# A change to a kernel

A Trainium2 kernel in raw Bass. Each change is traced through the code before it is run; then its result is given, and at the end why.

## The inputs

From the reference program:

~~~python
D_MODEL = 1024
BATCH = 1
SEQ = 512
DEPTH = 2
GRID_W = 64
CTX_LEN = 256
N_MIXERS = 2
N_FNET_LAYERS = (DEPTH + 1) // 2
N_RWKV_LAYERS = DEPTH // 2
N_VRES_LAYERS = N_RWKV_LAYERS - 1
FNET_GROUPS = 4
FNET_GROUP_DIM = D_MODEL // FNET_GROUPS
HEAD_SIZE = 64
N_HEADS = D_MODEL // HEAD_SIZE
D_DECAY_LORA = 64
D_AAA_LORA = 64
D_MV_LORA = 32
D_GATE_LORA = 128
N_DIRS = 2
N_EXPERTS = 16
D_EXPERT = 1024
CAPACITY_FACTOR = 2
NORM_EPS = 1e-6
LNX_EPS = 64e-5
HEAD_DIM = 64
N_GROUP_HEADS = 4
GROUP_WIDTH = N_GROUP_HEADS * HEAD_DIM
MIX_WIDTH = 4 * GROUP_WIDTH
MLA_Q_RANK = 256
MLA_KV_RANK = 128
MLA_NOPE = 64
MLA_ROPE = 32
MLA_V = 64
SWA_KV_HEADS = 2
SWA_WINDOW = 128
IDX_HEADS = 8
IDX_DIM = 32
DSA_TOPK = 256
FOX_HEADS = 4
D_FF = 4 * D_MODEL
ROPE_THETA = 10000.0
Q_BLOCK = 128
EPS = 1e-6
IN_WIDTH = sum(IN_SPLITS)
_drawn_inputs = setup_inputs
def setup_inputs(seed=0):
    out = dict(first_inputs(seed))
    for name, value in second_inputs(seed + 1).items():
        if name != "x":
            out[name + "_2"] = value
    return out
def setup_inputs(seed=0):
    import zlib
    import numpy as np
    out = dict(_drawn_inputs(seed))
    spreads = {}
    factors = {'ada_b': 3.033,
     'fnet_bo': 7.535,
     'rw_w1': 3.38,
     'rw_w2': 3.361,
     'rw_lnx_b': 8.0,
     'mla_q_norm_2': 8.0,
     'mla_kv_norm_2': 5.794,
     'swa_sinks_2': 8.0,
     'fox_b_f_2': 3.88}
    for name, (base, spread) in spreads.items():
        noise = np.random.default_rng([zlib.crc32(name.encode()), seed]).standard_normal(out[name].shape)
        drawn = base * np.exp(spread * noise) if base else spread * noise
        out[name] = __import__('jax').numpy.asarray(drawn.astype(out[name].dtype))
    for name, factor in factors.items():
        out[name] = (out[name] * factor).astype(out[name].dtype)
    return out
~~~

## The kernel

This version passes the check below. Parts that the changes do not touch are left out, as marked.

~~~python
# ... lines 1 to 6 stand in the diff
KT = D // 128
NX, NC = 512, 256
NE = 16
CAPX, CAPC = 2 * NX // NE, 2 * NC // NE
FILL = CAPX + CAPC
HALF = 512
# ... lines 13 to 17 left out
CH, GC = 64, 4
NCH, NCX = (NX + NC) // CH, NX // CH
# ... lines 20 to 26 left out
for _name, _w in [("c", 16), ("ada_b", 96), ("norm_g", 32), ("fnet_bo", 8), ("final_g", 8), ("mix", 48),
                  ("rwp", 81), ("router", 256), ("layer2", 54), ("final2", 8)]:
# ... lines 29 to 33 left out
for _name, _w in [("ident", 128), ("ones", 128), ("headones", 128), ("iota_row", CAPX), ("rows", 6),
                  ("chunk", 780), ("level", 12 * CH), ("strict", 2 * CH), ("incl", 2 * CH),
                   ("eye2", CH)]:
# ... lines 37 to 41 left out
for _name, _w in [("cos64", 512), ("sin64", 512), ("cos32", 512), ("sin32", 512), ("rot64", 128), ("rot32", 128),
                  ("causal", 896), ("hide", 256), ("upto", 896)]:
# ... lines 44 to 48 left out
for _name, _w in [("C", 2 * 129), ("S", 2 * 128), ("cx", 2 * 257), ("cc", 129), ("sx", 2 * 255), ("sc", 127), ("alt", 386), ("w128", 1024)]:
# ... lines 50 to 57 left out
}
RK_PE, RK_DVE, RK_ACT, RK_POOL = [], [], [], []
for _d in range(2):
    _a = 1 - _d
# ... lines 62 to 73 stand in the diff
    RK_PE += [("bk", _a, 2), ("am", _a, 2), ("ar", _d, 2), ("bc", _d, 2), ("y", _d, 2)]
    RK_DVE += [("pp",)] if _d else []
# ... lines 76 to 118 stand in the diff
        RK_FREE[_name] = {_b: [(_e, _s, _was - _before) for _e, _s in _steps] for _b in RK_READ[_name] if _b in _last
                          for _was, _steps in [_last[_b]]}
        for _b, _steps in RK_READ[_name].items():
            _last[_b] = (_before, _steps)
# ... lines 123 to 125 left out
ATTENTION = [(_v, _i) for _v in VARIANTS for _i in range(NX // 128)]
# ... lines 127 to 146 left out
for _u in range(len(ATTENTION)):
    _more = _u + 1 < len(ATTENTION)
# ... lines 149 to 155 left out
TURNED = ["cqi0", "cqi1", "cki", "akr", "bk", "bq0", "qr0", "qr1", "bq1", "cq0", "cq1", "ck0", "ck1"]
AT_BANK, AT_FREE = {}, {}
_read = {}
for _j, _name in enumerate(AT_PE):
    _k = _name[0]
    _b = {"L": _name[-1], "T": 4 + _name[-1] % 2 if _k == "T" else 0, "A": 6, "OT": 7}.get(_k, _j % 8)
    _by = {"L": ("act", "exp"), "T": ("act", "pt"), "A": ("dve", "ev"), "OT": ("act", "ot"), "rot": ("dve", "r")}.get(_k, ("act", _k)) + _name[1:]
    if _k == "x" and _name[1] in TURNED:
        _by = ("dve", "u") + _name[1:]
    if _name in (("uq", 2), ("uq", 3)):
        _by = ("dve", "u", TURNED[4 + _name[1]])
    if _k == "ss":
        _by = ("act", "root")
# ... lines 169 to 174 left out
    def next(self, *name):
        at = place_in(self.order, name)
        n, self.last = at - self.last, at
        assert n > 0, name
        return n
    def one(self, *name):
        n = self.next(*name)
        assert n == 1, name
        return n
# ... lines 184 to 206 left out
EX_BANK = {
# ... lines 208 to 232 left out
        self.bank, self.width = 0, 8
# ... lines 234 to 237 left out
    def next(self, name):
        self.t[name].n += 1
        return self.t[name].at()
    def first_bank(self):
        self.bank = 0
# ... lines 243 to 279 left out
def build(nc, slabs_d, vecs_d, tabs1_d, tabs2_d, aux_d, lora_d, x_d, ctx_d, out_d, kv_d):
# ... lines 281 to 284 left out
    stack = ExitStack()
    with stack:
        def sb(name, shape):
            return stack.enter_context(nc.sbuf_tensor(name, shape, f32))
        def sem(name):
            return stack.enter_context(nc.semaphore(name))
        ring = [sb(f"ring{s}", [128, KT, HALF]) for s in range(RING)]
        resx, resc = sb("resx", [128, KT, NX]), sb("resc", [128, KT, NC])
        hx, hc = sb("hx", [128, KT, NX]), sb("hc", [128, KT, NC])
        vecs, tabs1 = sb("vecs_sb", [128, NVEC]), sb("tabs1_sb", [128, NTAB1])
        mod = sb("mod", [128, 2, 6, KT, 2])
        mods = mod[:, :, :, :, :].rearrange("p l j k c -> p (l j k) c")
# ... lines 297 to 303 stand in the diff
        kv_staged, kv_stored, k_loaded, v_loaded, g_loaded = (sem(n) for n in ("kv_staged", "kv_stored", "k_loaded", "v_loaded", "g_loaded"))
        ex_filled, ex_drained, ex_drained_act = (sem(n) for n in ("ex_filled", "ex_drained", "ex_drained_act"))
        norm_dve, norm_act, norm_pe, norm_pool = (sem(n) for n in ("norm_dve", "norm_act", "norm_pe", "norm_pool"))
# ... lines 307 to 313 left out
        class K:
            wrong = set()
            banks = P
# ... lines 317 to 369 left out
        aff = aff_wide[:, :, 0:NE]
# ... lines 371 to 386 left out
        index = stack.enter_context(nc.sbuf_tensor("index", [128, 2], mybir.dt.uint32))
# ... lines 388 to 419 left out
        sqs, o = cut(work, o, NX), o + NX
# ... lines 421 to 424 left out
        lnx, o = cut(work, o, 2), o + 2
# ... lines 426 to 429 left out
        NT, MT = [], []
# ... lines 431 to 433 left out
        T = MT
        bd, o = cut(work, o, 768), o + 768
        kd, o = cut(work, o, 768), o + 768
# ... lines 437 to 439 left out
        Ex, o = cut(work, o, NX), o + NX
        XX, o = cut(work, o, 2, NCH, CH), o + 2 * 768
        NL, o = cut(work, o, NCH, CH), o + 768
        WU, o = cut(work, o, NCH, 2 * CH), o + 2 * 768
        Vt, o = cut(work, o, NCH, CH), o + 768
        kn, o = cut(work, o, 768), o + 768
        ksum, o = cut(work, o, NX), o + NX
        ksr, o = cut(work, o, NX), o + NX
        bonus, o = cut(work, o, NX), o + NX
        assert o <= rw0 + 2 * KT * 768 + 3 * 768, o
        X, XT = XX[:, 0, :, :], XX[:, 1, :, :]
# ... lines 451 to 460 left out
        ar = [cut(ring_b, at, NCH, 2 * CH) for at in (0, 1536)]
        E3 = ring_b[:, 3072:3840]
        Z = [Zs[:, d * CH:(d + 1) * CH] for d in range(2)]
        ETd, ETa = ([ETs[:, (2 * q + d) * NCH:(2 * q + d + 1) * NCH] for d in range(2)] for q in range(2))
        At, Bc, Rt = [], [], []
# ... lines 466 to 469 left out
        eye2 = tab("eye2")
# ... lines 471 to 531 left out
        OT = hx
# ... lines 533 to 575 left out
        CHUNKED = "p (c n) -> p c n"
        def rk_done(engine, p, *name):
            order = {"pe": RK_PE, "dve": RK_DVE, "act": RK_ACT, "pool": RK_POOL}[engine]
            return {"pe": rk_pe, "dve": rk_dve, "act": rk_act, "pool": rk_pool}[engine], rk_count(order, p, name)
        def rk_bank(*name):
            return P[list(RK_READ[name])[0]]
        block = stack.enter_context(nc.Block())
        @block.sync
        def _(sp):
# ... lines 585 to 597 left out
            def experts(l, first, apart):
                ahead = RING if l == 0 else 2 * RING
                others = {1: ("act", "g0"), 3: ("dve", "hid0"), 5: ("act", "g1"), 7: ("dve", "hid1"), 10: ("dve", "ys0"), 11: ("dve", "ys1")}
                def pair(i, last=False):
                    by_pe = 0
                    for q in range(12):
                        if q in others:
                            engine, step = others[q]
# ... lines 606 to 667 left out
        def _(pe):
# ... lines 669 to 723 left out
            def late_slab(n):
                pe.wait_ge(slab_loaded[me.slot()], me.landed())
                w = me.next_slab()
                bank, q = (P[5], n) if n < 4 else (P[6], n - 4) if n < 6 else (P[5], n - 6) if n < 10 else (P[4], n - 10)
# ... lines 728 to 822 left out
            def moe(l, ctx):
# ... lines 824 to 889 left out
                with me.loop("expert_ctx" if ctx else "expert", NE // 2) as i:
                    def bank(name):
                        b, engine, step, before = EX_BANK[ctx][name]
# ... lines 893 to 1040 left out
                    if k < KT - 1:
                        m.then_inc(mix_used, 1)
                if what != "r":
                    pe.drain().then_inc(slab_used, 1)
# ... lines 1045 to 1060 stand in the diff
                    if last:
                        pe.wait_ge(*rk_done(engine, p + last[0], *order[last[1] - 1]))
                pe.sem_inc(pe_steps)
                return [P[b] for b in RK_READ[name]]
            def chunks(b):
                return range(GC * b, GC * b + GC)
            def first_levels(p, d, *groups):
                for b in groups:
# ... lines 1069 to 1071 left out
                    m.then_inc(rk_pe, rk.one("x0", d, b))
            def turned_values(p):
                pe.wait_ge(v_loaded, p * 16 + 16)
                for h, cc in enumerate((range(0, 8), range(8, NCH))):
# ... lines 1076 to 1078 left out
                    m.then_inc(rk_pe, rk.one("vt", h))
            def lora_products(p, d):
                if d == 0:
                    pe.wait_ge(k_loaded, p * 32 + 64)
                for h, (at, n) in enumerate(((NC, NX), (0, NC))):
                    outw, outa = banks(p, "pre", d, h)
                    pe.matmul(outw[:, 0:n], wa2[two[d], 0:128], HW[two[d], at:at + n], start=True, stop=True)
                    pe.matmul(outa[:, 0:n], wa2[two[1 - d], 128:256], HA[two[1 - d], at:at + n], start=True, stop=True).then_inc(rk_pe, rk.next("pre", d, h))
            def key_sums(p):
                for h, (at, n) in enumerate(((0, NC), (NC, NX))):
                    out, = banks(p, "kn", h, after=[("act", 0, "kq")])
                    mm(out[:, 0:n], headones, kn[:, at:at + n], 0, 1).then_inc(rk_pe, rk.next("kn", h))
            def head_sums(p, name, x, engine, step):
                out, = banks(p, name, after=[(engine, 0) + step])
                mm(out[:, :], headones, x, 0, 1).then_inc(rk_pe, rk.next(name))
            def gate_product(p):
                pe.wait_ge(g_loaded, p * 16 + 16)
                out, = banks(p, "gate", after=[("act", 0, "var")])
                mm(out[:, :], g2p, HG, 0, 1).then_inc(rk_pe, rk.next("gate"))
            def values_in(p, d):
                for b in range(3):
                    out, = banks(p, "mv", d, b, after=[("act", 0, "vt", 1), ("dve", 1 - d, "mt", d, b)])
# ... lines 1101 to 1127 stand in the diff
                for name, src in (("sb", bd), ("sk", kd)):
                    out, = banks(p, name, d, b, after=[("dve", 0, "kds", d)])
                    for q, c in enumerate(chunks(b)):
                        m = heads2(out[:, q * 128:q * 128 + n], src[:, c * CH:(c + 1) * CH], ar[d][:, c, 0:n])
                    m.then_inc(rk_pe, rk.next(name, d, b))
            def turned_keys(p, d, b):
                out, = banks(p, "bk", d, b)
                for q, c in enumerate(chunks(b)):
                    for h, src in enumerate((bd, kd)):
                        m = turn2(out[:, q * 128 + h * CH:q * 128 + (h + 1) * CH], src[:, c * CH:(c + 1) * CH])
                m.then_inc(rk_pe, rk.next("bk", d, b))
                out, = banks(p, "am", d, b)
                for q, c in enumerate(chunks(b)):
# ... lines 1141 to 1147 stand in the diff
            def chunk_matrices(p, d, b):
                out, = banks(p, "ar", d, b, after=[("act", 0, "wu", d, b)] + [("pool", 1 - d, "qm", d, b)] * (b > 0))
                for q, c in enumerate(chunks(b)):
                    m = heads2(out[:, q * 128:q * 128 + CH], WU[:, c, 0:CH], BK[d][:, c, 0:CH])
                    if b:
                        m = heads2(out[:, q * 128 + CH:(q + 1) * 128], WU[:, c, 0:CH], QB[d][:, c - GC, :])
                m.then_inc(rk_pe, rk.one("ar", d, b))
# ... lines 1155 to 1158 left out
                m.then_inc(rk_pe, rk.one("bc", d, b))
                if b:
                    out, = banks(p, "y", d, b)
                    for q, c in enumerate(chunks(b)):
                        heads2(out[:, q * CH:(q + 1) * CH], WU[:, c, CH:128], QB[d][:, c - GC, :], 0, 2)
                        m = heads2(out[:, q * CH:(q + 1) * CH], Vt[:, c, :], QK[d][:, c - GC, :], 1, 2)
                    m.then_inc(rk_pe, rk.one("y", d, b))
            lora_products(-1, 0)
            key_sums(-1)
            for b in range(3):
# ... lines 1169 to 1174 stand in the diff
                    if d == 0:
                        turned_values(p)
                    first_levels(p, d, 0)
                    lora_products(p, a)
                    first_levels(p, d, 1, 2)
# ... lines 1180 to 1196 stand in the diff
                    scores(p, a, 1)
                    inverse_times(p, d, 1)
                    inverse_times(p, d, 2)
                    if d == 0:
                        head_sums(p, "mean", Y, "dve", ("yf", 1))
# ... lines 1202 to 1208 left out
            pe.wait_ge(*rk_done("dve", KT - 1, *RK_DVE[-1]))
            pe.wait_ge(*rk_done("act", KT - 1, *RK_ACT[-1]))
# ... lines 1211 to 1215 left out
            pe.wait_ge(*rk_done("dve", KT, "res"))
# ... lines 1217 to 1235 left out
            with me.loop("layer", 2) as l:
# ... lines 1237 to 1268 left out
                def logits(u, pair):
# ... lines 1270 to 1272 left out
                    outs = []
# ... lines 1274 to 1295 left out
                def times_values(u, h):
# ... lines 1297 to 1300 left out
                    vt, vc = values(v, h)
# ... lines 1302 to 1479 left out
        def _(act):
# ... lines 1481 to 1600 left out
            ONE = lambda z, n=GC: z.rearrange(CHUNKED, c=n)
            def copied(p, dst, src, *name):
                act.wait_ge(*rk_done("pe", p, *({"nt": "sb"}.get(name[0], name[0]),) + name[1:]))
                act.activation(dst, src, ACT.Copy).then_inc(rk_act, rk.next(*name))
# ... lines 1605 to 1607 left out
            def squared_keys(p):
                act.wait_ge(k_loaded, p * 32 + 64)
                act.activation(kn, ktile, ACT.Square, scale=pp[:, 4:5]).then_inc(rk_act, rk.next("kq"))
            def sigmoids(p, d):
                act.wait_ge(*(rk_done("dve", p, "pp") if d == 0 else rk_done("dve", p - 1, "kds", 0)))
                for h, (names, lo, hi) in enumerate(((("pw", "pa"), GC, NCH), (("pwc", "pac"), 0, GC))):
                    n = (hi - lo) * CH
                    act.wait_ge(*rk_done("pe", p, "pre", d, h))
                    bw, ba = (P[b] for b in RK_READ["pre", d, h])
                    act.activation(lw65[:, lo:hi, 1:65], bw[:, 0:n].rearrange(CHUNKED, c=hi - lo), ACT.Sigmoid, bias=pp[:, d:d + 1]).then_inc(rk_act, rk.next(names[0], d))
                    act.activation(bd[:, lo * CH:hi * CH], ba[:, 0:n], ACT.Sigmoid, bias=pp[:, 2 + d:3 + d]).then_inc(rk_act, rk.next(names[1], d))
                act.wait_ge(*rk_done("act", p, "pac", d))
                act.activation(kd, bd, ACT.Identity, bias=pp[:, 9:10], scale=pp[:, 5:6]).then_inc(rk_act, rk.next("ka", d))
            def logs(p, dst, bank, bias, scale, *name):
                act.wait_ge(*rk_done("pe", p, *name))
                act.activation(dst, bank, ACT.Ln, bias=bias, scale=scale).then_inc(rk_act, rk.next(*name))
            def key_logs(p):
                logs(p, kn[:, 0:NC], rk_bank("kn", 0)[:, 0:NC], eps[:, 0:1], 1.0, "kn", 0)
                logs(p, kn[:, NC:768], rk_bank("kn", 1)[:, :], eps[:, 0:1], 1.0, "kn", 1)
            def key_roots(p):
                act.wait_ge(*rk_done("act", p, "kn", 1))
                act.activation(kn, kn, ACT.Exp, scale=-0.5).then_inc(rk_act, rk.next("kr"))
            def variance_logs(p):
                logs(p, sqs, rk_bank("var")[:, :], eps[:, 1:2], 1.0 / CH, "var")
            def variance_roots(p):
                act.wait_ge(*rk_done("act", p, "var"))
                act.activation(sqs, sqs, ACT.Exp, scale=-0.5).then_inc(rk_act, rk.next("rs"))
            def squares(p):
                act.wait_ge(*rk_done("dve", p, "cen"))
                act.activation(sqs, Yc, ACT.Square).then_inc(rk_act, rk.next("sq"))
            def affine(p):
                act.wait_ge(*rk_done("dve", p, "yn"))
                act.activation(Yc, Yc, ACT.Identity, bias=lnx[:, 1:2], scale=lnx[:, 0:1]).then_inc(rk_act, rk.next("aff"))
            def decays(p, d):
                act.wait_ge(*rk_done("dve", p, "scan", d))
# ... lines 1643 to 1646 left out
                act.activation(E3.rearrange(CHUNKED, c=NCH), incl, ACT.Exp, scale=-DECAY).then_inc(rk_act, rk.next("exps", d))
            def score_copy(p, d, b):
                if b:
                    act.wait_ge(*rk_done("pe", p, "sb", d, b))
                    act.activation(QB[d][:, GC * b - GC:GC * b, :], ONE(rk_bank("sb", d, b)[:, :])[:, :, CH:128], ACT.Copy)
                copied(p, NT[d][:, GC * b:GC * b + GC, :], ONE(rk_bank("sb", d, b)[:, :])[:, :, 0:CH], "nt", d, b)
            def key_copies(p, d, b):
                copied(p, BK[d][:, GC * b:GC * b + GC, :], ONE(rk_bank("bk", d, b)[:, :]), "bk", d, b)
# ... lines 1655 to 1660 stand in the diff
            key_roots(-1)
            decays(-1, 0)
            for b in range(3):
                score_copy(-1, 0, b)
                key_copies(-1, 0, b)
            assert rk.rest() == 0
            for p in range(KT):
                for d in range(2):
                    a = 1 - d
                    if d == 0:
                        turned_values(p)
                    sigmoids(p, a)
                    if d == 1:
                        squared_keys(p)
                    for b in range(3):
# ... lines 1676 to 1682 stand in the diff
                            key_roots(p)
                            variance_roots(p)
                        if l == 2:
                            decays(p, a)
                        if l == 3 and d == 1:
                            affine(p)
# ... lines 1689 to 1714 left out
            with me.loop("layer", 2) as l:
# ... lines 1716 to 1720 left out
                def copied(dst, src, *name, scale=1.0):
                    act.wait_ge(*at_done("pe", l, *name))
                    act.activation(dst, src, ACT.Copy, scale=scale).then_inc(at_act, ak.one(*name))
# ... lines 1724 to 1831 left out
        def _(v):
# ... lines 1833 to 1845 left out
            def bc(x, *shape):
                return x.to_broadcast(list(shape))
# ... lines 1848 to 1934 left out
            def moe(l, ctx):
# ... lines 1936 to 1957 left out
                af, am = aff[:, 0:tiles, :], amax[:, 0:tiles]
# ... lines 1959 to 2109 left out
            def r_of(slot):
                return Rx[:, bass.ds(slot, 1), :].rearrange("p a b -> p (a b)")
            def parameters(p):
# ... lines 2113 to 2116 left out
                v.tensor_scalar(column(9), column(5), -1.0, 1.0, ALU.mult, ALU.add).then_inc(rk_dve, rk.next("pp"))
            def totals(p, d):
                v.wait_ge(*rk_done("act", p - 1 if d == 0 else p, "exps", d))
                v.tensor_copy(ETd[d], ETa[d]).then_inc(rk_dve, rk.one("et", d))
            def first_levels(p, d):
                for b in range(3):
                    v.wait_ge(*rk_done("pe", p, "x0", d, b))
# ... lines 2124 to 2136 stand in the diff
                    c = CHAIN[d][j]
                    v.scalar_tensor_tensor(Z[d], rk_bank("z", d, j)[:, 0:CH], ETd[d][:, c:c + 1], Bc[d][:, c, :], ALU.mult, ALU.add).then_inc(rk_dve, rk.next("z", d, j))
                else:
                    v.tensor_tensor(Y, Y, P[7][:, :], ALU.add).then_inc(rk_dve, rk.next("yf", d))
            def scan(p, d):
                v.wait_ge(*rk_done("act", p, "pac", d))
# ... lines 2143 to 2146 left out
                m.then_inc(rk_dve, rk.next("scan", d))
            def normed_keys(p):
                v.wait_ge(*rk_done("act", p, "kr"))
                v.scalar_tensor_tensor(kn, ktile, column(4), kn, ALU.mult, ALU.mult).then_inc(rk_dve, rk.next("kkn"))
            def raw_keys(p, d):
                v.wait_ge(*rk_done("act", p, "ka", d))
# ... lines 2153 to 2171 stand in the diff
                cs_, xb = slice(GC * b, GC * b + GC), slice(GC * b - GC, GC * b)
                incl_d = bc(tab("incl")[:, d * CH:(d + 1) * CH].unsqueeze(1), 128, GC, CH)
                v.wait_ge(*rk_done("pe", p, "sk", d, b))
                p3 = rk_bank("sk", d, b)[:, :].rearrange(CHUNKED, c=GC)
                if b:
                    v.tensor_tensor(QK[d][:, xb, :], p3[:, :, CH:128], incl_d, ALU.mult)
                v.tensor_tensor(MT[d][:, cs_, :], p3[:, :, 0:CH], bc(tab("strict")[:, d * CH:(d + 1) * CH].unsqueeze(1), 128, GC, CH), ALU.mult).then_inc(rk_dve, rk.next("mt", d, b))
            def centred(p):
                v.wait_ge(*rk_done("pe", p, "mean"))
                v.scalar_tensor_tensor(Yc, rk_bank("mean")[:, :], -1.0 / CH, Y, ALU.mult, ALU.add).then_inc(rk_dve, rk.next("cen"))
            def normed(p):
                v.wait_ge(*rk_done("act", p, "rs"))
                v.tensor_tensor(Yc, Yc, sqs, ALU.mult).then_inc(rk_dve, rk.next("yn"))
            def with_bonus(p):
                v.wait_ge(*rk_done("act", p, "aff"))
                v.tensor_tensor(Yc, Yc, bonus, ALU.add).then_inc(rk_dve, rk.next("res1"))
            def gated(p):
                v.wait_ge(*rk_done("pe", p, "gate"))
                v.wait_ge(*rk_done("dve", p, "res1"))
                v.tensor_tensor(r_of(p), Yc, rk_bank("gate")[:, :], ALU.mult).then_inc(rk_dve, rk.next("res"))
            def bonuses(p):
                v.wait_ge(*rk_done("pe", p, "bonus"))
                v.tensor_tensor(bonus, rk_bank("bonus")[:, :], vtile[:, NC:768], ALU.mult).then_inc(rk_dve, rk.one("bonus"))
            def chunk_matrices(p, d, b):
                cs_, xb = slice(GC * b, GC * b + GC), slice(GC * b - GC, GC * b)
# ... lines 2197 to 2200 left out
                v.tensor_tensor(At[d][:, cs_, :], p3[:, :, 0:CH], bc(eye2.unsqueeze(1), 128, GC, CH), ALU.add).then_inc(rk_dve, rk.one("ar", d, b))
                v.wait_ge(*rk_done("pe", p, "bc", d, b))
                p3 = rk_bank("bc", d, b)[:, 0:256].rearrange(CHUNKED, c=GC)
                v.tensor_tensor(Bc[d][:, cs_, :], p3, bc(ETd[d][:, cs_].unsqueeze(2), 128, GC, CH), ALU.mult).then_inc(rk_dve, rk.one("bc", d, b))
                if b:
# ... lines 2206 to 2208 left out
                    if d == 0:
                        v.tensor_copy(y, p2).then_inc(rk_dve, rk.one("y", d, b))
                    else:
                        v.tensor_tensor(y, y, p2, ALU.add).then_inc(rk_dve, rk.one("y", d, b))
            def first_state(p, d):
                v.wait_ge(*rk_done("dve", p, "bc", d, 2))
                v.tensor_copy(Z[d], Bc[d][:, CHAIN[d][0], :]).then_inc(rk_dve, rk.one("zi", d))
# ... lines 2216 to 2219 left out
            v.memset(eps[:, 1:2], 64e-5)
            v.drain()
            parameters(-1)
# ... lines 2223 to 2229 stand in the diff
            v.drain().then_inc(rk_dve, rk.rest())
            for p in range(KT):
                for d in range(2):
                    a = 1 - d
                    if d == 1:
# ... lines 2235 to 2267 stand in the diff
                    masked_scores(p, a, 2)
                    chunk_matrices(p, d, 1)
                    chunk_matrices(p, d, 2)
# ... lines 2271 to 2487 left out
        def _(pool):
# ... lines 2489 to 2528 left out
            def masked_scores(p, d, b):
                xb = slice(GC * b - GC, GC * b)
                pool.wait_ge(*rk_done("act", p, "nt", d, b))
                pool.tensor_tensor(QB[d][:, xb, :], QB[d][:, xb, :], tab("incl")[:, d * CH:(d + 1) * CH].unsqueeze(1).to_broadcast([128, GC, CH]),
                                   ALU.mult).then_inc(rk_pool, rk.next("qm", d, b))
# ... lines 2534 to 2538 left out
            for p in range(KT):
                for d in range(2):
                    for l in range(6):
                        mask = levels[:, d, l, :].unsqueeze(1).to_broadcast([128, GC, CH])
                        for b in range(3):
                            cs_ = slice(GC * b, GC * b + GC)
                            before = p - 1 if d == 0 else p
                            if l == 0:
                                pool.wait_ge(*rk_done("act", before, "wu", 1 - d, b))
                                pool.wait_ge(*rk_done("act", before, "nt", d, b))
# ... lines 2549 to 2555 stand in the diff
                                m = pool.tensor_tensor(XT[:, cs_, :], NL[:, cs_, :], eye2.unsqueeze(1).to_broadcast([128, GC, CH]), ALU.add)
                            m.then_inc(rk_pool, rk.one("nl", d, l, b))
                    masked_scores(p, 1 - d, 1)
                    masked_scores(p, 1 - d, 2)
# ... lines 2560 to 2641 left out
    for name, T, at in (("x", 512, 0), ("c", 256, 257)):
# ... lines 2643 to 2701 left out
    (acq, ackv, akr, bq, bk, bv, cq, ck, cv, cqi, cki, cw, dq, dk, dv, df) = cols
# ... lines 2703 to 2759 left out
~~~

## The check

Each version is built for the chip and then run in the instruction-level simulator with its race detector on. The run must end, and the outputs must be finite and agree with the reference within bounds. A version can fail by a data race, a semaphore race, a deadlock, NaN or inf, wrong values, a read of memory that it has not written, or a refusal by the build. The simulator fills memory that was never written with NaN and refuses most reads of bytes that still belong to an earlier tile.

## Change 1, to the kernel above

~~~diff
--- before.py
+++ after.py
@@ -1,6 +1,7 @@
 import concourse.bass as bass
 from concourse import mybir
 from contextlib import ExitStack, contextmanager
+import itertools
 import math
 import numpy as np
 D = 1024
@@ -62,12 +63,12 @@
     _z = [("z", _a, _j) for _j in range(1, 12)]
     RK_PE += [("vt", 0), ("vt", 1)] if _d == 0 else []
     RK_PE += [("x0", _d, 0), ("pre", _a, 0), ("pre", _a, 1), ("x0", _d, 1), ("x0", _d, 2)]
-    RK_PE += [("mv", _d, _b) for _b in range(3)] + [("kn", 0), ("kn", 1)] * _d
+    RK_PE += [("mv", _d, _b) for _b in range(3)] + [("kn", 0), ("kn", 1), ("var",)] * _d
     for _l in range(1, 6):
-        RK_PE += [("T", _d, _l, _b) for _b in range(3)]
-        for _b in range(3):
-            RK_PE += [("XX", _d, _l, _b)] + [_z.pop(0) for _ in range(min(1, len(_z)))]
-        RK_PE += {1: [("var",), ("bonus",)], 2: [("gate",)]}.get(_l, []) * _d
+        RK_PE += [("T", _d, _l, 0), ("T", _d, _l, 1)] + [_z.pop(0) for _ in range(min(1, len(_z)))] + [("T", _d, _l, 2)]
+        RK_PE += [("XX", _d, _l, 0)] + [_z.pop(0) for _ in range(min(1, len(_z)))] + [("XX", _d, _l, 1), ("XX", _d, _l, 2)]
+        RK_PE += [_z.pop(0) for _ in range(min(1, len(_z)))]
+        RK_PE += [("gate",), ("bonus",)] * (_d == 1 and _l == 4)
     RK_PE += [("sb", _a, 0), ("sk", _a, 0), ("wu", _d, 0), ("bk", _a, 0), ("am", _a, 0), ("sb", _a, 1), ("sk", _a, 1)]
     RK_PE += [("wu", _d, 1), ("wu", _d, 2)] + ([] if _d else [("mean",)]) + [("bk", _a, 1), ("am", _a, 1)]
     RK_PE += [("ar", _d, 0), ("bc", _d, 0), ("sb", _a, 2), ("sk", _a, 2), ("ar", _d, 1), ("bc", _d, 1), ("y", _d, 1)]
@@ -76,43 +77,48 @@
     RK_DVE += [("et", _d)] + [("x0", _d, _b) for _b in range(3)]
     _z = [("z", _a, _j) for _j in range(1, 11)] + [("yf", _a)]
     for _l in range(1, 6):
-        for _b in range(3):
-            RK_DVE += [("XX", _d, _l, _b)] + [_z.pop(0) for _ in range(min(1, len(_z)))]
-        RK_DVE += {1: [("scan", _a)] + [("kkn",)] * _d, 2: [("kdk", _a), ("bdk", _a), ("ksm", _a)] + [("yn",)] * _d,
-                   3: [("ara", _a), ("arr", _a)],
-                   4: [("bds", _a), ("kds", _a)] + ([("res1",), ("lnx",)] if _d else [("ksr",)]),
-                   5: [("res",), ("bonus",)] * _d + [("mt", _a, 0)]}[_l]
-    RK_DVE += [("mt", _a, 1)] + ([] if _d else [("cen",)]) + [("ar", _d, 0), ("bc", _d, 0), ("mt", _a, 2)]
+        _more = {1: [[("scan", _a)], [("kkn",)] * _d], 2: [[("kdk", _a), ("bdk", _a)], [("ksm", _a)] + [("yn",)] * _d],
+                 3: [[("ara", _a)], [("arr", _a)]], 4: [[("bds", _a)], [("kds", _a)] + ([("res1",), ("lnx",)] if _d else [("ksr",)])], 5: [[], []]}[_l]
+        RK_DVE += [("T", _d, _l, 0), ("T", _d, _l, 1)] + [_z.pop(0) for _ in range(min(1, len(_z)))] + [("T", _d, _l, 2)]
+        RK_DVE += [_z.pop(0) for _ in range(min(1, len(_z)))] + _more[0] + [_z.pop(0) for _ in range(min(1, len(_z)))] + _more[1]
+    RK_DVE += [("mt", _a, 0)]
+    RK_DVE += [("mt", _a, 1)] + ([("res",), ("bonus",)] if _d else [("cen",)]) + [("ar", _d, 0), ("bc", _d, 0), ("mt", _a, 2)]
     RK_DVE += [("ar", _d, 1), ("bc", _d, 1), ("y", _d, 1), ("ar", _d, 2), ("bc", _d, 2), ("y", _d, 2), ("zi", _d)]
     RK_ACT += [] if _d else [("vt", 0), ("vt", 1)]
     RK_ACT += [("pw", _a), ("pa", _a), ("pwc", _a), ("pac", _a), ("ka", _a)] + [("kq",)] * _d
     RK_ACT += [("mv", _d, _b) for _b in range(3)]
     for _l in range(1, 6):
-        RK_ACT += [("T", _d, _l, _b) for _b in range(3)]
+        RK_ACT += [("XX", _d, _l, _b) for _b in range(3)]
         RK_ACT += {1: [("kn", 0), ("kn", 1), ("var",), ("kr",), ("rs",)] * _d, 2: [("exps", _a)], 3: [("aff",)] * _d}.get(_l, [])
     RK_ACT += [("nt", _a, 0), ("wu", _d, 0), ("bk", _a, 0), ("am", _a, 0), ("nt", _a, 1), ("wu", _d, 1), ("wu", _d, 2)]
     RK_ACT += [("bk", _a, 1), ("am", _a, 1)] + ([] if _d else [("sq",)]) + [("nt", _a, 2), ("bk", _a, 2), ("am", _a, 2)]
     RK_POOL += [("nl", _d, _l, _b) for _l in range(6) for _b in range(3)] + [("qm", _a, 1), ("qm", _a, 2)]
 RK_READ = {}
-_xx, _t, _a4 = 0, 0, 0
+_a4 = 0
 for _name in RK_PE:
     _k, _rest = _name[0], _name[1:]
     if _k == "pre":
         RK_READ[_name] = {(4, 2)[_rest[1]]: [("act", (("pw", "pwc")[_rest[1]], _rest[0]))],
                           (5, 3)[_rest[1]]: [("act", (("pa", "pac")[_rest[1]], _rest[0]))]}
-    elif _k in ("x0", "XX", "ar", "bc", "y"):
-        RK_READ[_name] = {_xx % 2: [("dve", _name)]}
-        _xx += 1
-    elif _k in ("mv", "T", "wu"):
-        RK_READ[_name] = {2 + _t % 2: [("act", _name)]}
-        _t += 1
+    elif _k == "XX" and _rest[1] < 5:
+        _pair = 4 * ((3 * _rest[1] + _rest[2]) % 2)
+        RK_READ[_name] = {_pair: [("act", _name)], _pair + 1: [("act", _name)]}
     elif _k == "z":
-        RK_READ[_name] = {6: [("dve", _name)]} if _rest[1] < 11 else {7: [("dve", ("yf", _rest[0]))]}
+        RK_READ[_name] = {6: [("dve", _name)]} if _rest[1] < 11 else {}
+        if _rest[1] == GC:
+            RK_READ[_name][7] = [("dve", ("yf", _rest[0]))]
+    elif _k in ("sb", "sk", "bk", "am"):
+        RK_READ[_name] = {4 + _a4 % 2: [("dve", ("mt",) + _rest)] if _k == "sk" else [("act", ("nt" if _k == "sb" else _k,) + _rest)]}
+        _a4 += 1
+    elif _k == "T":
+        RK_READ[_name] = {2 + (3 * _rest[1] + _rest[2]) % 2: [("dve", _name)]}
+    elif _k in ("x0", "XX", "mv", "wu", "ar", "bc", "y"):
+        _bank = {"x0": (0, 1, 0), "XX": (4, 1, 0), "mv": (2, 3, 2), "wu": (2, 3, 2), "ar": (0, 0, 1), "bc": (1, 1, 0), "y": (None, 0, 1)}[_k][_rest[-1]]
+        RK_READ[_name] = {_bank: [("act" if _k in ("XX", "mv", "wu") else "dve", _name)]}
     else:
-        RK_READ[_name] = {4 + _a4 % 2: {
-            "sb": [("act", ("nt",) + _rest)], "sk": [("dve", ("mt",) + _rest)],
-            "mean": [("dve", ("cen",))], "gate": [("dve", ("res",))], "bonus": [("dve", ("bonus",))]}.get(_k, [("act", _name)])}
-        _a4 += 1
+        _bank, _by = {"vt": ((4, 5)[(_rest or (0,))[0]], ("act", _name)), "kn": ((4, 5)[(_rest or (0,))[0]], ("act", _name)), "var": (7, ("act", _name)),
+                      "mean": (7, ("dve", ("cen",))), "gate": (7, ("dve", ("res",))), "bonus": (6, ("dve", _name))}[_k]
+        RK_READ[_name] = {_bank: [_by]}
 RK_FREE, _last = {}, {}
 for _before in (1, 0):
     for _name in RK_PE:
@@ -297,7 +303,8 @@
         cell = sb("cell", [1, 1])[:, :]
         tiny = sb("tiny", [128, 1])[:, :]
         work = sb("work", [128, WORK])
-        P = [stack.enter_context(nc.psum_tensor(f"bank{i}", [128, 512], f32)) for i in range(8)]
+        PB = stack.enter_context(nc.psum_tensor("bank", [128, 8, 512], f32))
+        P = [PB[:, i, :] for i in range(8)]
         slab_loaded = [sem(f"slab_loaded{s}") for s in range(2 * RING)]
         at_pe, at_dve, at_act, pe_steps = (sem(n) for n in ("at_pe", "at_dve", "at_act", "pe_steps"))
         rk_pe, rk_dve, rk_act, rk_pool = (sem(n) for n in ("rk_pe", "rk_dve", "rk_act", "rk_pool"))
@@ -1045,16 +1052,16 @@
             pe.wait_ge(mix_drained, results)
             two = (slice(0, 64), slice(64, 128))
             rk = Steps(RK_PE)
-            def heads2(out, lhsT, rhs, k=0, n=1):
-                for r in two:
-                    m = pe.matmul(out[r], lhsT[r], rhs[r], start=(k == 0), stop=(k == n - 1))
+            def heads2(out, lhsT, rhs, k=0, n=1, across=False):
+                for r, other in (two, two[::-1]):
+                    m = pe.matmul(out[other if across else r], lhsT[r], rhs[r], start=(k == 0), stop=(k == n - 1))
                 return m
             def turn2(out, in_):
                 return heads2(out, in_, eye2)
             def banks(p, *name, after=()):
                 front, back = isinstance(p, int) and p < 0, isinstance(p, int) and p == KT
                 freed = [(engine, before) + step for steps in RK_FREE[name].values() for engine, step, before in steps
-                         if not (front and (step[0] in ("bonus", "res") or engine == "act" and step in RK_ACT[:RK_ACT.index(("pw", 0))])) and not (back and step[0] != "z")]
+                         if not (front and (step[0] in ("bonus", "res", "XX") or engine == "act" and step in RK_ACT[:RK_ACT.index(("pw", 0))])) and not (back and step[0] != "z")]
                 for engine in ("dve", "act", "pool"):
                     order = {"dve": RK_DVE, "act": RK_ACT, "pool": RK_POOL}[engine]
                     last = max(((-step[1], place_in(order, step[2:])) for step in list(after) + freed if step[0] == engine), default=None)
@@ -1101,27 +1108,26 @@
                     for q, c in enumerate(chunks(b)):
                         m = heads2(out[:, q * CH:(q + 1) * CH], MT[d][:, c, :], Vt[:, c, :])
                     m.then_inc(rk_pe, rk.one("mv", d, b))
-            def level_t(p, d, l):
-                for b in range(3):
-                    out, = banks(p, "T", d, l, b, after=[("pool", 0, "nl", d, l, b), ("dve", 0, "XX", d, l - 1, b) if l > 1 else ("dve", 0, "x0", d, b)])
-                    for q, c in enumerate(chunks(b)):
-                        m = heads2(out[:, q * CH:(q + 1) * CH], NL[:, c, :], X[:, c, :])
-                    m.then_inc(rk_pe, rk.one("T", d, l, b))
+            def level_t(p, d, l, b):
+                out, = banks(p, "T", d, l, b, after=[("pool", 0, "nl", d, l, b), ("act", 0, "XX", d, l - 1, b) if l > 1 else ("dve", 0, "x0", d, b)])
+                for q, c in enumerate(chunks(b)):
+                    m = heads2(out[:, q * CH:(q + 1) * CH], NL[:, c, :], X[:, c, :], across=l > 1)
+                m.then_inc(rk_pe, rk.one("T", d, l, b))
             def level_x(p, d, l, b):
-                out, = banks(p, "XX", d, l, b, after=[("act", 0, "T", d, l, b)])
+                outs = banks(p, "XX", d, l, b, after=[("dve", 0, "T", d, l, b)])
                 for q, c in enumerate(chunks(b)):
                     if l < 5:
-                        heads2(out[:, q * CH:(q + 1) * CH], XT[:, c, :], T[d][:, c, :])
-                    m = heads2(out[:, 256 + q * CH:256 + (q + 1) * CH], T[d][:, c, :], XT[:, c, :])
+                        heads2(outs[0][:, q * CH:(q + 1) * CH], XT[:, c, :], T[d][:, c, :], across=l > 1)
+                    m = heads2(outs[-1][:, q * CH:(q + 1) * CH], T[d][:, c, :], XT[:, c, :], across=l in (1, 5))
                 m.then_inc(rk_pe, rk.one("XX", d, l, b))
             def chain(p, d, j):
                 c = CHAIN[d][j]
-                out, = banks(p, "z", d, j, after=[("dve", d, "zi", d) if j == 1 else ("dve", 0, "z", d, j - 1)]
+                out = banks(p, "z", d, j, after=[("dve", d, "zi", d) if j == 1 else ("dve", 0, "z", d, j - 1)]
                              + [("dve", d, "yf", 1 - d)] * (j == GC))
                 if c >= GC:
                     m = heads2(P[7][:, CH * (c - GC):CH * (c - GC + 1)], Z[d], Rt[d][:, c - GC, :])
                 if j < NCH - 1:
-                    m = heads2(out[:, 0:CH], At[d][:, c, :], Z[d])
+                    m = heads2(out[0][:, 0:CH], At[d][:, c, :], Z[d])
                 m.then_inc(rk_pe, rk.next("z", d, j))
             def scores(p, d, b):
                 n = 2 * CH if b else CH
@@ -1141,7 +1147,7 @@
                     m = turn2(out[:, q * CH:(q + 1) * CH], ar[d][:, c, 0:CH])
                 m.then_inc(rk_pe, rk.next("am", d, b))
             def inverse_times(p, d, b):
-                out, = banks(p, "wu", d, b, after=[("dve", 0, "XX", d, 5, b), ("act", 0, "mv", d, b)])
+                out, = banks(p, "wu", d, b, after=[("act", 0, "XX", d, 5, b), ("act", 0, "mv", d, b)])
                 for q, c in enumerate(chunks(b)):
                     m = heads2(out[:, q * 128:(q + 1) * 128], XT[:, c, :], AM[d][:, c, :])
                 m.then_inc(rk_pe, rk.one("wu", d, b))
@@ -1169,6 +1175,8 @@
                 scores(-1, 0, b)
                 turned_keys(-1, 0, b)
             pe.drain().then_inc(rk_pe, rk.rest())
+            pe.wait_ge(*rk_done("act", -1, *RK_ACT[-1]))
+            pe.wait_ge(*rk_done("dve", -1, *RK_DVE[-1]))
             for p in range(KT):
                 for d in range(2):
                     a = 1 - d
@@ -1180,17 +1188,24 @@
                     values_in(p, d)
                     if d == 1:
                         key_sums(p)
+                        head_sums(p, "var", sqs, "act", ("sq",))
+                    steps = iter(range(1, NCH))
                     for l in range(1, 6):
-                        level_t(p, d, l)
-                        for b in range(3):
-                            level_x(p, d, l, b)
-                            if 3 * l + b < NCH + 2:
-                                chain(p, a, 3 * l + b - 2)
-                        if (d, l) == (1, 1):
-                            head_sums(p, "var", sqs, "act", ("sq",))
+                        level_t(p, d, l, 0)
+                        level_t(p, d, l, 1)
+                        for j in itertools.islice(steps, 1):
+                            chain(p, a, j)
+                        level_t(p, d, l, 2)
+                        level_x(p, d, l, 0)
+                        for j in itertools.islice(steps, 1):
+                            chain(p, a, j)
+                        level_x(p, d, l, 1)
+                        level_x(p, d, l, 2)
+                        for j in itertools.islice(steps, 1):
+                            chain(p, a, j)
+                        if (d, l) == (1, 4):
+                            gate_product(p)
                             head_sums(p, "bonus", ksr, "dve", ("ksr",))
-                        if (d, l) == (1, 2):
-                            gate_product(p)
                     scores(p, a, 0)
                     inverse_times(p, d, 0)
                     turned_keys(p, a, 0)
@@ -1655,6 +1670,13 @@
                 copied(p, AM[d][:, GC * b:GC * b + GC, 0:CH], ONE(rk_bank("am", d, b)[:, 0:256]), "am", d, b)
             def inverse_copy(p, d, b):
                 copied(p, WU[:, GC * b:GC * b + GC, :], ONE(rk_bank("wu", d, b)[:, :]), "wu", d, b)
+            def level_copy(p, d, l, b):
+                cs_ = slice(GC * b, GC * b + GC)
+                if l < 5:
+                    pair = list(RK_READ["XX", d, l, b])[0]
+                    copied(p, XX[:, :, cs_, :], PB[:, pair:pair + 2, 0:256].rearrange("p x (c n) -> p x c n", c=GC), "XX", d, l, b)
+                else:
+                    copied(p, XT[:, cs_, :], ONE(rk_bank("XX", d, l, b)[:, 0:256]), "XX", d, l, b)
             sigmoids(-1, 0)
             squared_keys(-1)
             key_logs(-1)
@@ -1676,7 +1698,7 @@
                         copied(p, AM[d][:, GC * b:GC * b + GC, CH:128], ONE(rk_bank("mv", d, b)[:, 0:256]), "mv", d, b)
                     for l in range(1, 6):
                         for b in range(3):
-                            copied(p, T[d][:, GC * b:GC * b + GC, :], ONE(rk_bank("T", d, l, b)[:, 0:256]), "T", d, l, b)
+                            level_copy(p, d, l, b)
                         if l == 1 and d == 1:
                             key_logs(p)
                             variance_logs(p)
@@ -2124,13 +2146,9 @@
                     v.tensor_tensor(X[:, GC * b:GC * b + GC, :], rk_bank("x0", d, b)[:, 0:256].rearrange(CHUNKED, c=GC),
                                     bc(eye2.unsqueeze(1), 128, GC, CH), ALU.add).then_inc(rk_dve, rk.one("x0", d, b))
             def level(p, d, l, b):
-                v.wait_ge(*rk_done("pe", p, "XX", d, l, b))
-                p4 = rk_bank("XX", d, l, b)[:, :].rearrange("p (x c n) -> p x c n", x=2, c=GC)
-                cs_ = slice(GC * b, GC * b + GC)
-                if l < 5:
-                    v.tensor_tensor(XX[:, :, cs_, :], XX[:, :, cs_, :], p4, ALU.add).then_inc(rk_dve, rk.one("XX", d, l, b))
-                else:
-                    v.tensor_tensor(XT[:, cs_, :], XT[:, cs_, :], p4[:, 1, :, :], ALU.add).then_inc(rk_dve, rk.one("XX", d, l, b))
+                v.wait_ge(*rk_done("pe", p, "T", d, l, b))
+                v.tensor_tensor(T[d][:, GC * b:GC * b + GC, :], rk_bank("T", d, l, b)[:, 0:256].rearrange(CHUNKED, c=GC),
+                                bc(eye2.unsqueeze(1), 128, GC, CH), ALU.add).then_inc(rk_dve, rk.one("T", d, l, b))
             def chain(p, d, j):
                 v.wait_ge(*rk_done("pe", p, "z", d, j))
                 if j < NCH - 1:
@@ -2153,19 +2171,22 @@
                 v.tensor_tensor(kd, kd, ktile, ALU.mult).then_inc(rk_dve, rk.next("kdk", d))
                 v.wait_ge(*rk_done("dve", p if d == 0 else p - 1, "kkn"))
                 v.tensor_tensor(bd, bd, kn, ALU.mult).then_inc(rk_dve, rk.one("bdk", d))
+            def keys_summed(p, d):
                 v.wait_ge(*rk_done("dve", p, "kdk", d))
                 if d == 0:
-                    v.tensor_copy(ksum, kd[:, NC:768]).then_inc(rk_dve, rk.one("ksm", d))
+                    v.tensor_copy(ksum, kd[:, NC:768]).then_inc(rk_dve, rk.next("ksm", d))
                 else:
-                    v.tensor_tensor(ksum, ksum, kd[:, NC:768], ALU.add).then_inc(rk_dve, rk.one("ksm", d))
-            def decayed_queries(p, d):
+                    v.tensor_tensor(ksum, ksum, kd[:, NC:768], ALU.add).then_inc(rk_dve, rk.next("ksm", d))
+            def decayed_sums(p, d):
                 v.wait_ge(*rk_done("act", p, "exps", d))
                 v.scalar_tensor_tensor(ar[d][:, :, 0:CH], kn.rearrange(CHUNKED, c=NCH), -1.0, lw65[:, :, 1:65], ALU.mult, ALU.mult).then_inc(rk_dve, rk.next("ara", d))
-                v.tensor_tensor(ar[d][:, GC:NCH, CH:128], r_of(p + 2 if d == 0 else p + 1).rearrange(CHUNKED, c=NCX), Ex.rearrange(CHUNKED, c=NCX), ALU.mult).then_inc(rk_dve, rk.one("arr", d))
-            def decayed_keys(p, d):
+            def decayed_queries(p, d):
+                v.tensor_tensor(ar[d][:, GC:NCH, CH:128], r_of(p + 2 if d == 0 else p + 1).rearrange(CHUNKED, c=NCX), Ex.rearrange(CHUNKED, c=NCX), ALU.mult).then_inc(rk_dve, rk.next("arr", d))
+            def decayed_bs(p, d):
                 v.wait_ge(*rk_done("dve", p, "ksm", d))
                 v.tensor_tensor(bd, bd, E3, ALU.mult).then_inc(rk_dve, rk.next("bds", d))
-                v.tensor_tensor(kd, kd, E3, ALU.mult).then_inc(rk_dve, rk.one("kds", d))
+            def decayed_keys(p, d):
+                v.tensor_tensor(kd, kd, E3, ALU.mult).then_inc(rk_dve, rk.next("kds", d))
             def weighted_keys(p):
                 v.scalar_tensor_tensor(ksr, ksum, column(6), r_of(p + 1), ALU.mult, ALU.mult).then_inc(rk_dve, rk.one("ksr"))
             def masked_scores(p, d, b):
@@ -2223,7 +2244,10 @@
             scan(-1, 0)
             normed_keys(-1)
             raw_keys(-1, 0)
+            keys_summed(-1, 0)
+            decayed_sums(-1, 0)
             decayed_queries(-1, 0)
+            decayed_bs(-1, 0)
             decayed_keys(-1, 0)
             for b in range(3):
                 masked_scores(-1, 0, b)
@@ -2235,33 +2259,45 @@
                         parameters(p)
                     totals(p, d)
                     first_levels(p, d)
+                    steps = iter(range(1, NCH))
                     for l in range(1, 6):
-                        for b in range(3):
-                            level(p, d, l, b)
-                            if 3 * l + b < NCH + 2:
-                                chain(p, a, 3 * l + b - 2)
+                        level(p, d, l, 0)
+                        level(p, d, l, 1)
+                        for j in itertools.islice(steps, 1):
+                            chain(p, a, j)
+                        level(p, d, l, 2)
+                        for j in itertools.islice(steps, 1):
+                            chain(p, a, j)
                         if l == 1:
                             scan(p, a)
-                            if d == 1:
-                                normed_keys(p)
-                        if l == 2:
+                        elif l == 2:
                             raw_keys(p, a)
+                        elif l == 3:
+                            decayed_sums(p, a)
+                        elif l == 4:
+                            decayed_bs(p, a)
+                        for j in itertools.islice(steps, 1):
+                            chain(p, a, j)
+                        if l == 1 and d == 1:
+                            normed_keys(p)
+                        elif l == 2:
+                            keys_summed(p, a)
                             if d == 1:
                                 normed(p)
-                        if l == 3:
+                        elif l == 3:
                             decayed_queries(p, a)
-                        if l == 4:
+                        elif l == 4:
                             decayed_keys(p, a)
                             if d == 1:
                                 with_bonus(p)
                                 v.tensor_copy(lnx, lnxn).then_inc(rk_dve, rk.one("lnx"))
                             else:
                                 weighted_keys(p)
+                    masked_scores(p, a, 0)
+                    masked_scores(p, a, 1)
                     if d == 1:
                         gated(p)
                         bonuses(p)
-                    masked_scores(p, a, 0)
-                    masked_scores(p, a, 1)
                     if d == 0:
                         centred(p)
                     chunk_matrices(p, d, 0)
@@ -2549,7 +2585,7 @@
                             elif l == 1:
                                 pool.wait_ge(*rk_done("dve", p, "x0", d, b))
                             else:
-                                pool.wait_ge(*rk_done("act", p, "T", d, l - 1, b))
+                                pool.wait_ge(*rk_done("dve", p, "T", d, l - 1, b))
                             m = pool.tensor_tensor(NL[:, cs_, :], NT[d][:, cs_, :], mask, ALU.mult)
                             if l == 0:
                                 pool.drain()
~~~

### Trace

1. The diff, hunk by hunk.
   - `itertools` is imported.
   - `RK_PE`: `var` follows `kn`; `T`, `XX` and `z` are interleaved anew; `gate`, `bonus` move to level 4.
   - `RK_DVE` takes the `T` steps and `RK_ACT` takes the `XX` steps.
   - `RK_READ`: new bank map. `XX` below level 5 takes a pair (0,1) or (4,5), `T` 2/3, `kn` 4/5, `var`, `mean`, `gate` 7, `bonus` 6.
   - PSUM becomes one tensor `PB` with eight slices `P`.
   - `heads2` gains `across`; `banks` skips `XX` in front.
   - `level_t`, `level_x`, `chain`, `inverse_times`: new waits and outputs.
   - PE gains two waits after its front drain; its loop is reordered.
   - ACT gets `level_copy`, DVE `level` writes `T`, DVE helpers are split and reordered.
   - Pool waits on DVE `T` instead of ACT `T`.

2. Does the new algebra hold? The old form added the product to `X`. Now `T = I + NL^T·X` and `X' = XT^T T`, `XT' = T^T XT`, so the same terms appear. Halves: at l=1 `T` is straight, X straight and XT crossed (`across=l in (1, 5)`). At l=2..4 `T` is crossed; XT and T crossed with `across=True` give straight X, and without it crossed XT. At l=5 crossing returns XT straight for `wu`. The layout closes.

3. Can two row tiles write one bank and quadrant? The loop gives (0:64 to 64:128) and (64:128 to 0:64) when crossed. X and XT use opposite crossing, but `outs[0]` and `outs[-1]` are different banks for l<5, and l=5 writes only XT. The Trainium skill's PSUM page places the collision at a shared bank and quadrant. Within each such output every quadrant has one row tile, and between outputs in one bank `banks` makes PE wait for the previous reader, so this is clean.

4. Is the ACT operand legal? `PB[:, pair:pair+2, 0:256]` becomes `p x c n` = [128,2,4,64], against `XX[:, :, cs_, :]` of the same shape. It is fp32 with partitions in dim 0, and the skill's advanced details page allows one instruction to read several PSUM banks.

5. DVE order, d=1, by hand. List: et, x0 ×3; l=1: T0, T1, z1, T2, z2, scan, z3, kkn. Code: `level` 0, 1, one step, `level` 2, one step, `scan`, one step, `normed_keys`. Level 2 gives z4, z5, z6. Level 4 gives z10 and then `yf`, with no third. After level 5: mt0, mt1, res, bonus, ar0, bc0, mt2. The counts behind `one` agree.

6. PE order, d=1: kn0, kn1, var; l=1: T0, T1, z1, T2, XX0, z2, XX1, XX2, z3; l=4 holds z10, z11, then gate, bonus. Code: `key_sums`, `head_sums(... "var")`, then the same sequence. Chain step 11 has an empty bank map, but `out[0]` is only touched under `j < NCH - 1`, so 11 < 11 is false and no index fails.

7. Bank 7: z with j=4 takes it, freed by `yf`. In d=1 `var` is before z4, and the ACT `var` read must release it. z11 precedes `gate`, whose release is `yf`; `gate` is then released by `res` before the next z4. No overlap is visible here. Bank 6: z10 is released by DVE z10 before `bonus`. This also closes.

8. Data hazards on `T`, `X`, `NL`. DVE overwrites `T[d]` for level l after PE `T` l, which follows XX l-1 on PE; the tensor page says matmuls complete in program order. ACT overwrites X after PE `XX`, later than the `T` read. Pool overwrites `NL` after DVE `T` l-1, so PE has finished reading. All are ordered.

9. Front: `pre` on 4,5,2,3 would wait for steady-state ACT readers; those lie before `("pw", 0)` and are dropped. `sb(0,0)` and `sk(0,0)` would wait for ACT `XX`, dropped by the added name. The two new PE waits use the last ACT and DVE steps of pass -1, which those engines reach without later PE steps. The front proceeds.

10. Which banks does `XX` reuse in d=1? For `("XX", 1, 1, 0)`: `4 * ((3*1 + 0) % 2)` = 4, so banks 4 and 5. Their last users are `("kn", 0)` in 4 and `("kn", 1)` in 5. Between lie `var` (7), T0, T1, T2 (3, 2, 3) and z1 (6), none in 4 or 5. Hence `RK_FREE` of this `XX` holds ("act", ("kn",0), 0) and ("act", ("kn",1), 0), with before = 0.

11. Does `banks` drop those? The exclusions need `front` or `back`; for p=0 neither is true. `last` on ACT is the position of `("kn", 1)`, and `if last:` emits `pe.wait_ge(*rk_done("act", 0, "kn", 1))` before the first matmul of `XX(1,1,0)`.

12. When does ACT do `kn`? `RK_ACT` for d=1, l=1 is XX0, XX1, XX2 and then `("kn", 0), ("kn", 1), ("var",)`. The body agrees: `for b in range(3): level_copy(p, d, l, b)` and only afterwards `if l == 1 and d == 1: key_logs(p)`. The first `level_copy(0,1,1,0)` runs `act.wait_ge(*rk_done("pe", p, "XX", 1, 1, 0))`.

13. Can either wait be met otherwise? PE needs `rk_act` to reach the count of kn1, which is four steps after the ACT `mv(1,2)` entry-relative XX0: XX0, XX1, XX2, kn0, kn1 make it five steps past `mv(1,2)`. ACT stops after `mv(1,2)`, awaiting the PE increment from `XX(1,1,0)`. Only ACT steps drive those `rk_act` counts, and PE increments it only after the wait. The cycle is closed: PE waits for kn1, ACT waits for XX0.

14. Did the old order have it? There `kn` shared 4/5, but `XX` used 0/1, and `T` used 2/3, so no level-1 step needed `kn` released. The new pair mapping creates the cycle. In d=0 banks 4,5 come from `pre`, read by ACT `pw`, `pa` before any `XX`, so d=0 passes.

15. Forecast: layout, operand forms and step lists hold, and no race is found before this point. At p=0, d=1, level 1, PE and ACT should wait on each other for ever, on every schedule. This is the first and certain fault.

Verdict before the run: it deadlocks (chance of passing: 4 in 100).

### Result

The version deadlocked.

~~~text
DeadlockException: Deadlock detected!
simulate(): machine quiescent with 40 timeline(s) still parked — deadlock:
  core 0 I-22023: parked on SemWait { wait: SyncWait { sync_type: semaphore, id: 110, ant_name: Some("rk_pe"), wait_mode: sem_ge_imm, wait_value: Some(243), wait_reg: None }, receive_overhead_ns: 8 }
  core 0 I-25801: parked on SemWait { wait: SyncWait { sync_type: semaphore, id: 110, ant_name: Some("rk_pe"), wait_mode: sem_ge_imm, wait_value: Some(244), wait_reg: None }, receive_overhead_ns: 7 }
[cut]
~~~

## Trying a fix

Steps 10 to 13 found it. By `RK_PE`, with 152 steps a pass, `rk_pe` 243 is likely ACT awaiting `XX(1,1,0)`, and 244 DVE awaiting the next step, `z2`; the rest is cut. ACT must read `kn` before its level 1 copies, in `RK_ACT` and body alike.

~~~diff
--- before.py
+++ after.py
@@ -89,6 +89,7 @@
     RK_ACT += [("mv", _d, _b) for _b in range(3)]
     for _l in range(1, 6):
+        RK_ACT += [("kn", 0), ("kn", 1), ("var",), ("kr",), ("rs",)] * (_d == 1 and _l == 1)
         RK_ACT += [("XX", _d, _l, _b) for _b in range(3)]
-        RK_ACT += {1: [("kn", 0), ("kn", 1), ("var",), ("kr",), ("rs",)] * _d, 2: [("exps", _a)], 3: [("aff",)] * _d}.get(_l, [])
+        RK_ACT += {2: [("exps", _a)], 3: [("aff",)] * _d}.get(_l, [])
     RK_ACT += [("nt", _a, 0), ("wu", _d, 0), ("bk", _a, 0), ("am", _a, 0), ("nt", _a, 1), ("wu", _d, 1), ("wu", _d, 2)]
     RK_ACT += [("bk", _a, 1), ("am", _a, 1)] + ([] if _d else [("sq",)]) + [("nt", _a, 2), ("bk", _a, 2), ("am", _a, 2)]
@@ -1698,6 +1699,4 @@
                         copied(p, AM[d][:, GC * b:GC * b + GC, CH:128], ONE(rk_bank("mv", d, b)[:, 0:256]), "mv", d, b)
                     for l in range(1, 6):
-                        for b in range(3):
-                            level_copy(p, d, l, b)
                         if l == 1 and d == 1:
                             key_logs(p)
@@ -1705,4 +1704,6 @@
                             key_roots(p)
                             variance_roots(p)
+                        for b in range(3):
+                            level_copy(p, d, l, b)
                         if l == 2:
                             decays(p, a)
~~~

ACT now needs only PE `kn` and `var`, both issued before level 1 on PE, so banks 4 and 5 are released without any `XX` step. `kn` and `sqs` keep their own waits, and the front and the tail still meet their ACT steps in list order. The counts move together. What remains is a second fault in the later half of `d == 1`, or in a left-out load that relied on the old place of `gate` or `bonus`. Chance of passing: 80 in 100.

The patched version passed the check.

The pass bears out the cause and shows no second fault in the simulator; the patched version was not run on a chip. The patch cures the cycle with the bank map kept. "ACT must read `kn` before" holds for that map with PE's `kn` ahead of level 1; other banks could serve too. `var`, `kr` and `rs` need not have moved; the level 1 copies now follow them. The forecast's word on the tail rests on left-out lines.

## Why change 1 failed

The rule comes from the code: an engine runs its waits in order, so the read that frees a bank has to stand ahead of any wait for the step that refills it. The old map kept `XX` on banks 0 and 1 and `T` on 2 and 3, away from `kn`. The Trainium skill's hang guide names unsatisfiable semaphore waits as a usual cause, so a chip would hang too.

The trace in hindsight. Steps 10 to 13 decided it, and they hold. The stop came in the d=1 half, so the front pass and the d=0 half were got through, as step 9 and the d=0 part of step 14 expect. Step 14 is too broad about the old order: `("var",)` and `("bonus",)`, listed at the end of level 1, took banks 4 and 5 next after `kn` and did need its release. ACT gave that release after the level 1 `T` copies, which needed neither of them, so no cycle arose. Step 5's list leaves out the leading `pp` of d=1, which the list and the body both have. Step 11 leaned on the left-out `rk_count`. The stop says nothing of the later bank 7 reuse, the crossed halves in d=1 or the values; the patched version's pass supports those in the simulator.

To carry over. When a change remaps PSUM banks in a hand-ordered multi-engine schedule, find each bank's previous reader and check that its engine reaches that read without first needing the step that now waits for the bank.
